# A change to a kernel

A Trainium2 kernel in raw Bass. Each change is traced through the code before it is run; then its result is given, and at the end why.

## The inputs

From the reference program:

~~~python
D_MODEL = 2048
BATCH = 1
SEQ = 512
DEPTH = 2
N_MIXERS = 2
ROPE_THETA = 500000.0
NORM_EPS = 1e-6
BLOCK = 128
POS_OFFSET_MAX = 1024
NEG_INF = -1e30
MLA_HEADS = 16
MLA_Q_RANK = 512
MLA_KV_RANK = 512
MLA_NOPE = 128
MLA_ROPE = 64
MLA_V = 128
MLA_WIDTH = MLA_HEADS * MLA_V
MLA_IN = MLA_Q_RANK + MLA_KV_RANK + MLA_ROPE + MLA_WIDTH
SWA_Q_HEADS = 32
SWA_KV_HEADS = 4
SWA_GROUP = SWA_Q_HEADS // SWA_KV_HEADS
SWA_HEAD_DIM = 64
SWA_WINDOW = 128
SWA_ROPE_DIM = SWA_HEAD_DIM // 4
SWA_WIDTH = SWA_Q_HEADS * SWA_HEAD_DIM
SWA_KV_WIDTH = SWA_KV_HEADS * SWA_HEAD_DIM
SWA_IN = SWA_WIDTH + 2 * SWA_KV_WIDTH + SWA_WIDTH
N_MLA = (DEPTH + 1) // 2
N_SWA = DEPTH // 2
DEPTH_2 = 1
CHUNK = 64
D_MIX = D_MODEL
SB_WIDTH = D_MIX // 2
LRU_WIDTH = D_MIX - SB_WIDTH
SB_HEAD_DIM = 128
SB_HEADS = SB_WIDTH // SB_HEAD_DIM
LRU_BLOCKS = 8
LRU_BLOCK_DIM = LRU_WIDTH // LRU_BLOCKS
CONV_WIDTH = 4
LRU_C = 8.0
Q_BLOCK = 128
EPS = 1e-6
D_IN = 4 * SB_WIDTH + 2 * LRU_WIDTH
def setup_inputs(seed=0):
    out = dict(first_inputs(seed))
    for name, value in second_inputs(seed + 1).items():
        if name != "x":
            out[name + "_2"] = value
    return out
def setup_inputs(seed=0):
    import zlib
    import numpy as np
    out = dict(_drawn_inputs(seed))
    spreads = {}
    factors = {'layer_norm': 3.785,
     'mla_q_norm': 8.0,
     'mla_kv_norm': 7.579,
     'swa_sinks': 6.419,
     'norm_gain_2': 5.326,
     'q_norm_gain_2': 8.0,
     'k_norm_gain_2': 8.0,
     'conv_b_2': 9.647,
     'lru_b_a_2': 64.0,
     'lru_b_x_2': 64.0}
    for name, (base, spread) in spreads.items():
        noise = np.random.default_rng([zlib.crc32(name.encode()), seed]).standard_normal(out[name].shape)
        drawn = base * np.exp(spread * noise) if base else spread * noise
        out[name] = __import__('jax').numpy.asarray(drawn.astype(out[name].dtype))
    for name, factor in factors.items():
        out[name] = (out[name] * factor).astype(out[name].dtype)
    return out
~~~

## The kernel

This version passes the check below. Parts that the changes do not touch are left out, as marked.

~~~python
from contextlib import ExitStack
import numpy as np
import concourse.bass as bass
from concourse import mybir
from concourse.alu_op_type import AluOpType as ALU
F32 = mybir.dt.float32
F32R = mybir.dt.float32r
I32 = mybir.dt.int32
ACT = mybir.ActivationFunctionType
AX = mybir.AxisListType
P = 128
S = 512
D = 2048
KC = D // P
# ... lines 15 to 30 left out
RAW, SPLIT, PIECES = 2, 8, 4
PIECE = 512
PHASES = {"load": (1, 0, 0), "in": (1, 1, 9), "mla": (H1 + 1, H1, 2), "y1": (1, 0, 0), "out1": (KC // 2, KC // 2, 2),
# ... lines 34 to 37 left out
PARAM = {}
# ... lines 39 to 48 left out
NCON = CONST["causal"].stop
NPARAM = columns(PARAM, [("g1", KC), ("g2", KC), ("gf", KC), ("g3", KC), ("gq", RC), ("gkv", RC), ("gq3", 1),
# ... lines 51 to 59 left out
        for phase, (bodies, _, _) in PHASES.items():
# ... lines 61 to 67 left out
class Queue:
    def __init__(self, eng, me, sems, steps, learn=None):
        self.eng, self.me, self.sems, self.steps, self.learn = eng, me, sems, steps, learn
        self.names, self.at, self.skipped, self.name = [], 0, 0, None
    def body(self, phase, i, full=True):
# ... lines 73 to 76 left out
    def after(self, step, body=None, phase=None):
        if self.learn is None:
            self.eng.wait_ge(self.sems[step[0]],
                             self.steps.value(phase or self.name, step, self.i if body is None else body))
    def mark(self, ins, step, rest=False):
        if self.learn is not None:
            if self.full:
                self.learn.setdefault(self.name, {}).setdefault(self.me, []).append(step)
            ins.then_inc(self.sems[self.me], 1)
            return
        at = self.names.index(step)
        assert at >= self.at, (self.name, self.me, step, self.names[self.at:])
        done = len(self.names) if rest else at + 1
        ins.then_inc(self.sems[self.me], self.skipped + done - self.at)
        self.at, self.skipped = done, 0
def lin(const, per, i):
    return const + i * per if per and not (isinstance(i, int) and i == 0) else const
class Tile:
    def __init__(self, phase, i, k=0):
        at = 0
        for name, (_, units, tiles) in PHASES.items():
            if name == phase:
                break
            at += units * tiles
        self.phase, self.i, self.k = phase, i, k
        self.per, self.at = PHASES[phase][2], at + k
        if PHASES[phase][1] == 1:
            self.per = 0
        self.slot = self.at % RAW
        self.static_first = self.per == 0 or isinstance(i, int) and i == 0
    def loaded(self):
        return lin(16 * (self.at // RAW + 1), 16 * self.per // RAW, self.i)
    def piece_slot(self, p):
        return (PIECES * self.at + p) % SPLIT
    def count(self, p, back=0):
        return lin(PIECES * self.at + p + 1 - back, PIECES * self.per, self.i)
    def has(self, back):
        return self.at >= back or not self.static_first
def rope_frequencies(rot):
    return (np.float32(THETA) ** (-np.arange(0, rot, 2, dtype=np.float32) / np.float32(rot))).astype(np.float32)
def constants():
# ... lines 118 to 135 left out
    c[:, CONST["ones"]] = 1
# ... lines 137 to 145 left out
    c[:, CONST["eps"]] = EPS
    c[:, CONST["one"]] = 1
    return c
def build(nc, t, x, positions, sinks, params, consts, w, out, learn=None):
    steps = Steps(t)
    x_dram = nc.dram_tensor("x_feature_major", (KC, P, S), F32).ap()
    y_dram = nc.dram_tensor("y_feature_major", (KC, P, S), F32).ap()
    PT_STEP = 3 * P
    with ExitStack() as ctx:
        def sb(name, shape, dt=F32, scope=ctx):
            return scope.enter_context(nc.sbuf_tensor(name, shape, dt))
        act_hi, act_lo = sb("act_hi", [P, KC, S], F32R), sb("act_lo", [P, KC, S], F32R)
        raw = sb("raw", [P, RAW, PIECES * PIECE])
        w_hi, w_lo = sb("w_hi", [P, SPLIT, PIECE], F32R), sb("w_lo", [P, SPLIT, PIECE], F32R)
        con, par = sb("con", [P, NCON]), sb("par", [P, NPARAM])
        rstd = sb("rstd", [P, S])
        acc = sb("acc", [P, S])
        square = sb("square", [P, 2, S])
        root = sb("root", [P, S])
        pos_i, pos_f = root[0:1, :].bitcast(I32), rstd[0:1, :]
        sink_row = sb("sink_row", [1, H2])
        with ExitStack() as scope:
            xT = sb("xT", [P, KC, S], F32, scope)
# ... lines 169 to 174 stand in the diff
            cos, sin = sb("cos", [P, S], F32, scope), sb("sin", [P, S], F32, scope)
            y_out = sb("y_out", [P, 2, S], F32, scope)
            rstd_kv = sb("rstd_kv", [P, S], F32, scope)
# ... lines 178 to 181 left out
            turned = square[:, 1, :]
            kn, kn_hi, kn_lo = qr, sb("kn_hi", [P, S], F32R, scope), sb("kn_lo", [P, S], F32R, scope)
            vT = acc
# ... lines 185 to 187 left out
            gate, th = square[:, 0, :], root
            angle, turns, acc_q, acc_kv = kn, prob[:, 0:S], acc, prob[:, S:2 * S]
# ... lines 190 to 192 left out
        with ExitStack() as scope:
# ... lines 194 to 208 left out
            s_gate, s_spin, s_th = square[:, 0, :], square[:, 1, :], root
# ... lines 210 to 230 left out
        pp = [ctx.enter_context(nc.psum_tensor(f"pp{i}", [P, S], F32)) for i in range(2)]
        ps = [ctx.enter_context(nc.psum_tensor(f"ps{i}", [P, S], F32)) for i in range(3)]
        pt = [ctx.enter_context(nc.psum_tensor(f"pt{i}", [P, S], F32)) for i in range(2)]
        po = ctx.enter_context(nc.psum_tensor("po", [P, S], F32))
        def sem(name):
            return ctx.enter_context(nc.semaphore(name))
# ... lines 237 to 245 left out
        def c(name, n=None):
            s = CONST[name]
            return con[:, s] if n is None else con[:, s.start + n:s.start + n + 1]
# ... lines 249 to 251 left out
        def g(name, n):
            return par[:, PARAM[name].start + n:PARAM[name].start + n + 1]
# ... lines 254 to 256 left out
            if tile.phase == "mla" and k == 1:
# ... lines 258 to 274 left out
        def load_tile(eng, tile):
            if tile.has(RAW):
                eng.wait_ge(s_lo, tile.count(0, back=PIECES * (RAW - 1) + 1))
# ... lines 278 to 281 left out
            if tile.phase == "mla" and tile.k == 1:
# ... lines 283 to 289 left out
        def hi(q, tile, p):
            if p == 0:
                q.eng.wait_ge(s_raw[tile.slot], tile.loaded())
                if tile.phase == "mla" and tile.k == 1:
# ... lines 294 to 297 left out
        def lo(q, tile, p):
            q.eng.wait_ge(s_hi, tile.count(p))
            s = tile.piece_slot(p)
            q.eng.tensor_tensor(split(w_lo, s), raw_piece(tile, p), split(w_hi, s).bitcast(F32),
                                ALU.subtract).then_inc(s_lo, 1)
        def multiply(q, tile, p, psum, a_hi, a_lo, chunk, start, stop, before=lambda chunk: None):
            q.eng.wait_ge(s_lo, tile.count(p))
            s = tile.piece_slot(p)
            for n in range(PIECE // P):
                before(chunk + n)
                wh, wl = w_hi[:, s, n * P:(n + 1) * P], w_lo[:, s, n * P:(n + 1) * P]
                ah, al = a_hi[:, chunk + n, :], a_lo[:, chunk + n, :]
                q.eng.matmul(psum[:, :], wh, ah, start=start and n == 0, stop=False)
                q.eng.matmul(psum[:, :], wh, al, start=False, stop=False)
                last = q.eng.matmul(psum[:, :], wl, ah, start=False, stop=stop and n == PIECE // P - 1)
            last.then_inc(s_used, 1)
        def multiply_tile(q, tile, psum, before=lambda chunk: None):
            for p in range(PIECES):
                multiply(q, tile, p, psum, act_hi, act_lo, 4 * p, p == 0, p == PIECES - 1, before)
        def multiplied(q, tile, p=PIECES - 1):
            q.eng.wait_ge(s_used, tile.count(p))
        def copy_hi(q, out, in_, step, scale=1.0):
            q.mark(q.eng.activation(out, in_, ACT.Copy if isinstance(scale, float) else ACT.Identity, scale=scale), step)
# ... lines 321 to 326 left out
        every = [("mla", "out1"), ("swa", "out2"), ("stick", "out3")]
        def loop(eng, a, b):
            return eng.Fori(a, b)
        def sync_program(eng):
            q = Queue(eng, "S", sems, steps, learn)
# ... lines 332 to 334 left out
            eng.dma_start(par[:, :], params).then_inc(s_const, 16)
# ... lines 336 to 343 left out
            spill(q, "x", 0)
            for k in range(2, 9):
                load_tile(eng, Tile("in", 0, k))
            attention_dmas(q, "mla", "out1", 0)
            output_dmas(q, 1, "kv")
            if LAYERS > 1:
                q.body("norm2", 0)
                load_tile(eng, Tile("kv", 0, 1))
                spill(q, "lo", 1)
# ... lines 353 to 355 left out
                q.after(f"A.hi{KC - 1}")
                eng.dma_start(s_con[:, :], consts[:, NCON:NCON + NSCON]).then_inc(s_scon, 16)
                eng.dma_start(s_pos_i, positions).then_inc(s_pos, 16)
                attention_dmas(q, "swa", "out2", 0)
                output_dmas(q, 2, "stick")
# ... lines 361 to 367 stand in the diff
                eng.dma_start(d_con[:, :], consts[:, CONST["strict"].start:CONST["strict01"].stop]).then_inc(s_dcon, 16)
                stick_dmas(q)
                output_dmas(q, 3, None)
        def spill(q, step, n):
            for part in range(4):
                q.after(f"V.{step}{4 * part + 3}")
                q.eng.dma_start(x_dram[4 * part:4 * part + 4].rearrange("c p s -> p c s"),
                                xT[:, 4 * part:4 * part + 4, :]).then_inc(s_spill, 16)
        def store_y(q, phase, body, tile_at, stored):
            q.after("V.y", body=body, phase=phase)
            q.eng.dma_start(y_dram[tile_at], (y_out if phase == "mla" else s_y)[:, 0, :]).then_inc(s_ystore, 16)
        def attention_dmas(q, phase, after, stored):
            units, tiles = PHASES[phase][1:]
# ... lines 381 to 393 left out
        def stick_dmas(q):
            units = PHASES["stick"][1]
            def lru_weights(i):
                if not (isinstance(i, int) and i == 0):
                    q.after("V.w_lo", body=i - 1, phase="stick")
                for n, name in enumerate(("lru_w_a_2", "lru_w_x_2")):
                    q.eng.dma_start(d_w[:, n, :], w[name][bass.ds(i, 1)].rearrange("o i j -> (o i) j")).then_inc(s_lru, 16)
# ... lines 401 to 411 left out
                        load_tile(q.eng, Tile("stick", i, k))
# ... lines 413 to 416 left out
                    load_tile(q.eng, Tile("stick", i, k))
# ... lines 418 to 425 left out
        def output_dmas(q, n, after):
# ... lines 427 to 429 left out
            q.eng.wait_ge(s_ystore, 16 + 16 * sum(YTILES[:n]))
# ... lines 431 to 434 left out
            q.eng.dma_start(xT[:, 0:2, :], x_dram[0:2].rearrange("c p s -> p c s")).then_inc(s_xfirst, 16)
            q.eng.dma_start(xT[:, 2:KC, :], x_dram[2:KC].rearrange("c p s -> p c s")).then_inc(s_xload, 16)
# ... lines 437 to 450 left out
        def store_out(q, i):
            for k in range(2):
                q.eng.wait_ge(s_copied[k], lin(1, 1, i))
                q.eng.dma_start(out.rearrange("(b p) d -> p b d", p=P)[:, :, bass.ds((i * 2 + k) * P, P)],
                                out_tok[:, k, :, :]).then_inc(s_out, 16)
# ... lines 456 to 468 left out
        def norm_T(q, phase, step, source, psum, signal):
            q.after(source, phase=phase)
            q.mark(q.eng.matmul(psum[:, :], c("ones"), acc[:, :], start=True, stop=True), signal)
# ... lines 472 to 480 left out
        def boundary_A(q, j, gain, src):
            copy_hi(q, act_hi[:, j, :], src[:, j, :], f"hi{j}", g(gain, j))
            if j >= 2:
                q.after(f"G.sum{j - 2}")
            q.mark(q.eng.activation(square[:, j % 2, :], src[:, j, :], ACT.Square), f"sq{j}")
        def boundary_V(q, j, gain, src):
            q.after(f"A.hi{j}")
            q.mark(q.eng.scalar_tensor_tensor(act_lo[:, j, :], src[:, j, :], g(gain, j), act_hi[:, j, :].bitcast(F32),
                                                ALU.mult, ALU.subtract), f"lo{j}")
# ... lines 490 to 523 left out
        def load_G(q):
            q.body("load", 0)
            for j in range(KC):
                sum_G(q, j, j == 0, acc[:, :], f"A.sq{j}")
        def sum_G(q, j, first, into, source, slot=None):
            q.after(source)
            s = square[:, j % 2, :]
            if not first:
                q.after(f"G.sum{j - 1}")
                q.mark(q.eng.tensor_tensor(into, into, s, ALU.add), f"sum{j}")
            else:
                q.mark(q.eng.tensor_copy(into, s), f"sum{j}")
# ... lines 536 to 541 stand in the diff
                else:
                    q.after(f"V.x{KC - 2 + k}", phase="load", body=0)
                multiply_tile(q, Tile("in", 0, k), pp[k % 2],
# ... lines 545 to 556 stand in the diff
            q.mark(m, "rq_tok")
        def rms_A(q, psum, width, source, step, out):
            q.after(source)
# ... lines 560 to 570 stand in the diff
                    if k >= 2:
                        q.after(f"G.sum{k - 2}")
                    q.mark(q.eng.activation(square[:, k % 2, :], c_raw[:, k % 2, :], ACT.Square), f"sq{k}")
                if k in (2, 4):
# ... lines 575 to 578 left out
            copy_hi(q, qr_hi[:, :], qr[:, :], "kt_hi")
            rms_A(q, ps[1], R1, "T.norms", "root_q", root_q)
            rms_A(q, ps[2], R1, "T.norms", "root_kv", root[:, :])
            q.after("V.kr")
# ... lines 583 to 595 stand in the diff
                if k == 0:
                    q.eng.wait_ge(s_spill, 64)
                    q.after(f"A.sq{KC - 1}", phase="load")
                    q.after(f"V.lo{KC - 1}", phase="load")
                dst = c_raw[:, k % 2, :] if k < KROPE else qr[:, :]
                q.mark(q.eng.tensor_tensor(dst, pp[k % 2][:, :], rstd[:, :], ALU.mult), f"ev{k}")
                if k < KROPE:
                    q.after(f"A.hi{k}")
                    gain = g("gq", k) if k < RC else g("gkv", k - RC)
                    q.mark(q.eng.scalar_tensor_tensor(c_lo[:, k, :], c_raw[:, k % 2, :], gain,
                                                        c_hi[:, k, :].bitcast(F32), ALU.mult, ALU.subtract), f"lo{k}")
                if k == 1:
                    q.after("T.pos", phase="load")
                if k in (1, 3):
                    angle_V(q, k // 2, pt[0][:, :], c("freq", 0), (angle[:, :], turns)[k // 2], root[:, :])
            q.after("A.kt_hi")
            sub_lo(q, qr_lo[:, :], qr[:, :], qr_hi[:, :], "kt_lo")
            q.after(f"G.sum{KROPE - 1}")
            rope_V(q, qr, pt[1], "T.turn", "k")
# ... lines 615 to 617 left out
            q.mark(q.eng.reciprocal(rstd_q, root_q), "rq")
            q.after("A.root_kv")
            q.mark(q.eng.reciprocal(rstd_kv[:, :], root[:, :]), "rkv")
            q.after("T.rq_tok")
            q.mark(q.eng.tensor_scalar(q_scale[:, :], pt[0][:, :].rearrange("p (b n) -> p b n", n=P)[:, :, 0],
                                         SCALE1, None, ALU.mult), "scale")
            hidden = slice(PT_STEP * 3 + 2 * P, PT_STEP * 3 + 3 * P)
            q.mark(q.eng.memset(pT_hi[:, hidden].bitcast(F32), 0.0), "z1")
            q.mark(q.eng.memset(pT_lo[:, hidden].bitcast(F32), 0.0), "z2")
# ... lines 627 to 632 left out
        def in_G(q):
            q.body("in", 0)
            q.after("T.norm")
            for k in range(KROPE):
                into = acc_q[:, :] if k < RC else acc_kv
                if k == RC:
                    q.after(f"G.sum{k - 1}")
                sum_G(q, k, k % RC == 0, into, f"A.sq{k}")
        OFF = [b * (b + 1) // 2 * P for b in range(NB)]
        SCORE = [ps[0][:, 0:256], ps[0][:, 256:512], ps[1][:, 0:384], ps[2][:, 0:512]]
        PT_BANK = [pt[0], pt[1], pt[0], pt[1]]
        QR, QN, KN, V = range(4)
# ... lines 645 to 648 left out
        def mla_T(q, i, proj, attn):
            q.body("mla", i, not isinstance(i, int))
            gate_tile, up = Tile("mla", i, 0), Tile("mla", i, 1)
            def gate_piece(p):
                if proj:
                    multiply(q, gate_tile, p, pp[0], act_hi, act_lo, 4 * p, p == 0, p == PIECES - 1)
            def up_piece(p, psum):
                if proj:
                    multiply(q, up, p, psum, *((c_hi, c_lo, 0) if p in (QR, QN) else (c_hi, c_lo, RC)), True, True)
            if attn:
                q.after("V.kn_lo", i - 1)
                q.after("V.qr_lo", i - 1)
                for b in reversed(range(NB)):
                    n = max(256, (b + 1) * P)
                    t_ = slice(b * P, (b + 1) * P)
                    products(q, SCORE[b][:, 0:n], (qn_hi[:, t_], qn_lo[:, t_]), (kn_hi[:, 0:n], kn_lo[:, 0:n]), True, False)
# ... lines 665 to 682 stand in the diff
                    if free:
                        q.after(free)
                    for j in range(b + 1):
# ... lines 686 to 689 left out
            gate_piece(2)
            turn(2, "V.v_lo")
            turn(1, "V.pt_lo3")
            gate_piece(3)
# ... lines 694 to 708 stand in the diff
                    q.after("V.y", i - 1)
                for j in range(NB):
                    first = min(j, 2) * P
# ... lines 712 to 714 left out
            if proj:
                q.after("V.qn_lo")
                up_piece(V, pp[0])
        def mla_A(q, i, proj, attn, nxt):
            q.body("mla", i, not isinstance(i, int))
            up = Tile("mla", i, 1)
            def up_hi(p):
                if proj:
                    hi(q, up, p)
            def next_hi(p):
                if nxt:
                    hi(q, nxt, p)
            if attn:
                for b in reversed(range(NB)):
                    w_ = (b + 1) * P
                    q.after("V.minus3" if b == 3 else "V.minus")
                    q.mark(q.eng.activation(prob[:, OFF[b]:OFF[b] + w_], SCORE[b][:, 0:w_], ACT.Exp,
                                              bias=minus[:, b:b + 1], scale=q_scale[:, b:b + 1],
# ... lines 733 to 735 left out
            if attn:
                q.after("T.vt")
                copy_hi(q, v_hi[:, :], pt[0][:, :], "v_hi")
            up_hi(2)
            up_hi(3)
            def turned_hi(b):
                if attn:
                    q.after(f"T.t{b}")
# ... lines 744 to 768 left out
            gate_tile, up = Tile("mla", i, 0), Tile("mla", i, 1)
# ... lines 770 to 820 left out
                q.mark(q.eng.tensor_copy(qr[:, :], pp[1][:, :]), "qr_ev")
# ... lines 822 to 846 left out
        def pipelined(q, body, phase, after, lookahead=True):
# ... lines 848 to 899 left out
        def output_A(q, n, after):
            phase, units = f"out{n}", PHASES[f"out{n}"][1]
            def unit(i, first, nxt):
                q.body(phase, i, not isinstance(i, int))
                for k in range(2):
                    t_ = Tile(phase, i, 1) if k == 0 else nxt
                    if t_:
                        for p in range(PIECES):
                            hi(q, t_, p)
                    if n < LAYERS:
                        q.after(f"V.x{k}")
                        if not first:
                            q.after(f"G.sum{k}", i - 1)
                        q.mark(q.eng.activation(square[:, k, :], xT[:, bass.ds(i * 2 + k, 1), :].rearrange("p o s -> p (o s)"), ACT.Square), f"sq{k}")
                    elif not first and k == 0:
                        tok(i - 1, 0)
                        tok(i - 1, 1)
            def tok(i, k):
# ... lines 918 to 920 left out
                q.eng.activation(out_tok[:, k, :, :], pt[k][:, :].rearrange("p (b n) -> p b n", n=P),
# ... lines 922 to 930 left out
        def output_V(q, n, after):
            phase, units = f"out{n}", PHASES[f"out{n}"][1]
            def unit(i, first, nxt):
                q.body(phase, i, not isinstance(i, int))
                for k in range(2):
                    t_ = Tile(phase, i, 1) if k == 0 else nxt
# ... lines 937 to 946 stand in the diff
                    q.mark(q.eng.tensor_tensor(dst, pp[k][:, :], old, ALU.add), f"x{k}")
            unit(0, True, Tile(phase, 1, 0))
            q.eng.wait_ge(s_xload, 16 * n)
# ... lines 950 to 952 left out
        def output_G(q, n):
            phase, units = f"out{n}", PHASES[f"out{n}"][1]
            if n == LAYERS:
                return
            def unit(i, first):
                q.body(phase, i, not isinstance(i, int))
                for k in range(2):
                    q.after(f"A.sq{k}")
                    if first and k == 0:
                        q.mark(q.eng.tensor_copy(acc[:, :], square[:, k, :]), "sum0")
                    else:
                        if k:
                            q.after("G.sum0")
                        else:
                            q.after("G.sum1", i - 1)
                        q.mark(q.eng.tensor_tensor(acc[:, :], acc[:, :], square[:, k, :], ALU.add), f"sum{k}")
# ... lines 969 to 971 left out
        def norm2_A(q):
            q.body("norm2", 0)
            q.after("V.x1", phase="out1", body=PHASES["out1"][0] - 1)
            q.eng.wait_ge(s_used, Tile("kv", 0, 0).count(0, back=1))
            for j in range(KC):
                copy_hi(q, act_hi[:, j, :], xT[:, j, :], f"hi{j}", g("g2", j))
        def norm2_V(q):
            q.body("norm2", 0)
            for j in range(KC):
                boundary_V(q, j, "g2", xT)
# ... lines 982 to 1106 left out
        def swa_T(q, i, proj, attn):
            q.body("swa", i, not isinstance(i, int))
            q_tile, gate_tile = Tile("swa", i, 0), Tile("swa", i, 1)
            def piece(tile, p, psum):
                if proj:
                    multiply(q, tile, p, psum, act_hi, act_lo, 4 * p, p == 0, p == PIECES - 1)
# ... lines 1113 to 1180 left out
        def swa_A(q, i, proj, attn, nxt):
# ... lines 1182 to 1188 left out
            def weights(h, half):
                if attn:
                    q.after(f"V.minus{h}{half}")
                    for b in (2 * half, 2 * half + 1):
                        q.mark(q.eng.activation(s_prob[:, h, b * 2 * P:(b + 1) * 2 * P],
                                                  BANKS[h][half][:, b % 2 * 2 * P:(b % 2 + 1) * 2 * P], ACT.Exp,
                                                  bias=s_minus[:, h, b:b + 1], scale=s_q_scale[:, b:b + 1],
# ... lines 1196 to 1232 left out
        def swa_V(q, i, proj, attn, nxt):
# ... lines 1234 to 1238 left out
            def next_lo(p):
                if nxt:
                    lo(q, nxt, p)
            def maxima(h, half):
                if attn:
                    q.after(f"T.s{h}{half}")
                    bank = BANKS[h][half][:, :]
                    band = sc("band")[:, half * 2 * P:half * 2 * P + S]
                    q.mark(q.eng.tensor_tensor(bank, bank, band, ALU.add), f"mask{h}{half}")
                    q.after(f"V.mask{h}{half}")
                    d = s_top[:, h, 2 * half:2 * half + 2]
                    q.mark(q.eng.tensor_reduce(d, bank.rearrange("p (b k) -> p b k", b=2), AX.X, ALU.max), f"top{h}{half}")
                    q.after(f"V.top{h}{half}")
                    q.mark(q.eng.tensor_tensor(d, d, s_q_scale[:, 2 * half:2 * half + 2], ALU.mult), f"scaled{h}{half}")
                    q.after(f"V.scaled{h}{half}")
                    if h == 0 and half == 0:
                        q.after("G.sink", i)
                    q.mark(q.eng.tensor_scalar(s_minus[:, h, 2 * half:2 * half + 2], d, s_sink[:, h:h + 1], -1.0,
                                                 ALU.max, ALU.mult), f"minus{h}{half}")
            def normalise(h):
                if attn:
                    q.after(f"A.sink{h}")
                    q.mark(q.eng.tensor_tensor(s_total[:, h, :], s_total[:, h, :], s_sinkexp[:, h, :], ALU.add), f"sum{h}")
                    q.after(f"V.sum{h}")
                    q.mark(q.eng.reciprocal(s_inv[:, h, :], s_total[:, h, :]), f"inv{h}")
                    q.after(f"V.inv{h}")
                    for b in range(NB):
                        pr = s_prob[:, h, b * 2 * P:(b + 1) * 2 * P]
                        m = q.eng.tensor_scalar(pr, pr, s_inv[:, h, b:b + 1], 0.5, ALU.mult, ALU.mult)
                    q.mark(m, f"norm{h}")
# ... lines 1269 to 1272 left out
                    sub_lo(q, s_pT_lo[:, a:b], pt[half][:, a - half * S:b - half * S], s_pT_hi[:, a:b], f"pt_lo{h}{half}")
            if attn:
                multiplied(q, Tile("swa", i - 1, 1))
# ... lines 1276 to 1283 stand in the diff
                q.after("A.tanh")
# ... lines 1285 to 1296 stand in the diff
                q.mark(q.eng.tensor_copy(s_q[:, :], pp[0][:, :]), "q_ev")
            next_lo(1)
            if proj:
# ... lines 1300 to 1304 left out
            if proj:
                q.after("T.turn")
# ... lines 1307 to 1311 left out
                q.mark(q.eng.tensor_tensor(s_q_lo[:, :], s_spin, s_q_hi[:, :].bitcast(F32), ALU.subtract), "q_lo",
                       rest=not attn)
            next_lo(3)
            if attn:
                q.after("T.pv1")
                q.eng.wait_ge(s_ystore, lin(16 * H1, 16, i))
                q.mark(q.eng.tensor_tensor(s_y[:, 0, :], po[:, :], s_y[:, 1, :], ALU.mult), "y")
        def swa_G(q, i, proj, attn):
# ... lines 1320 to 1323 left out
            if isinstance(i, int) and i == 1:
                q.after("V.v_lo1", phase="kv", body=0)
                q.after("G.z2", phase="kv", body=0)
            else:
                q.after("T.s11", i - 1)
            for half, (dst, src) in enumerate(((pairk_hi, s_k_hi), (pairk_lo, s_k_lo))):
                m = q.eng.tensor_copy(dst[:, :], src[:, bass.ds(kv, 1), :].bitcast(F32).rearrange("p o s -> p (o s)"))
# ... lines 1331 to 1333 left out
            q.mark(q.eng.tensor_copy(s_sink[:, :], s_sinks[:, bass.ds((i - 1) * 2, 2)]), "sink")
            if not (isinstance(i, int) and i == 1):
                q.after("T.pv1", i - 1)
            for dst, src in ((pair_hi, s_v_hi), (pair_lo, s_v_lo)):
                for h in range(2):
                    m = q.eng.tensor_copy(dst[:, h, :, h * HD2:(h + 1) * HD2],
                                          src[:, :, bass.ds(kv * HD2, HD2)].bitcast(F32))
# ... lines 1341 to 1387 stand in the diff
                q.after(f"V.rate{n[0]}")
                n[0] += 1
            a = lambda name: par[:, PARAM[name]]
            v = q.eng
            step(v.tensor_scalar(d_half_a[:, :], a("b_a"), 0.5, None, ALU.mult))
            step(v.tensor_scalar(d_half_x[:, :], a("b_x"), 0.5, None, ALU.mult))
            step(v.tensor_scalar(d_gq[:, :], g("gq3", 0), SCALE3, None, ALU.mult))
            step(v.memset(d_x[:, 0:CONV - 1], 0.0))
            hidden = slice(PT_STEP * 3 + 2 * P, PT_STEP * 3 + 3 * P)
            step(v.memset(d_pT_hi[:, hidden].bitcast(F32), 0.0))
            step(v.memset(d_pT_lo[:, hidden].bitcast(F32), 0.0))
            q.after("A.exp")
            step(v.tensor_scalar(d_u[:, :], d_t[:, :], 2.0, None, ALU.add))
            step(v.reciprocal(d_z[:, :], d_u[:, :]))
            step(v.tensor_tensor(d_z[:, :], d_z[:, :], d_t[:, :], ALU.mult))
            step(v.tensor_tensor(d_z2[:, :], d_z[:, :], d_z[:, :], ALU.mult))
            step(v.tensor_scalar(d_t[:, :], d_z2[:, :], 1 / 19, None, ALU.mult))
            for m in range(17, 2, -2):
                step(v.scalar_tensor_tensor(d_t[:, :], d_t[:, :], 1 / m, d_z2[:, :], ALU.add, ALU.mult))
            step(v.scalar_tensor_tensor(d_t[:, :], d_t[:, :], 1.0, d_z[:, :], ALU.add, ALU.mult))
# ... lines 1408 to 1418 stand in the diff
            def piece(k, p, psum):
                if proj:
                    multiply(q, Tile("stick", i, k), p, psum, act_hi, act_lo, 4 * p, p == 0, p == PIECES - 1)
# ... lines 1422 to 1430 left out
            if attn:
# ... lines 1432 to 1435 left out
                                 True, True)
                q.mark(m, "z")
                q.after("V.v_ev", i - 1)
# ... lines 1439 to 1448 stand in the diff
            turn(3, None)
            piece(Q3, 1, pp[0])
            turn(2, None)
            turn(1, "V.pt_lo3")
            piece(Q3, 2, pp[0])
            turn(0, "V.pt_lo2")
            piece(Q3, 3, pp[0])
            if proj:
                q.after("V.w_lo")
                for n in range(2):
                    m = products(q, ps[n][:, :], (d_w_hi[:, n, :], d_w_lo[:, n, :]), (d_xc_hi[:, :], d_xc_lo[:, :]), True, True)
                q.mark(m, "lru")
                q.after("V.gl_ev")
            piece(K3, 0, pp[1])
            piece(K3, 1, pp[1])
# ... lines 1464 to 1475 left out
            piece(K3, 2, pp[1])
# ... lines 1477 to 1479 left out
            q.mark(q.eng.matmul(pt[0][:, :], c("ones"), d_sq, start=True, stop=True), "q_norm")
            piece(K3, 3, pp[1])
            q.after("V.q_ev")
# ... lines 1483 to 1491 stand in the diff
            q.after("V.v_ev")
            q.after("A.q_root")
            for b in range(NB):
                m = q.eng.transpose(pt[0][:, b * P:(b + 1) * P], d_v[:, b * P:(b + 1) * P], c("ident"))
            q.mark(m, "vt")
            piece(GS, 2, pp[1])
            piece(GS, 3, pp[1])
        def stick_A(q, i, proj, attn, nxt):
            q.body("stick", i, not isinstance(i, int))
            def hi_(k, *pieces):
                t_ = (nxt if k == 6 else Tile("stick", i, k)) if (proj or k == 6) else None
                if t_:
                    for p in pieces:
                        hi(q, t_, p)
            def turned_hi(b):
                if attn:
                    q.after(f"T.t{b}")
                    copy_hi(q, query_block(d_pT_hi, b), PT_BANK[b][:, 0:(b + 1) * P].rearrange("p (j n) -> p j n", n=P),
                            f"pt_hi{b}")
            def rms(psum, source, step, out):
                q.after(source)
                q.mark(q.eng.activation(out, psum[:, :], ACT.Sqrt, bias=c("eps", 0), scale=1.0 / HD3), step)
            if attn:
                q.after("V.gate")
                q.mark(q.eng.activation(d_th[:, :], d_gate, ACT.Tanh, scale=0.5), "tanh_s")
                q.after("T.z")
# ... lines 1518 to 1520 left out
                q.after(f"A.abs{NB - 1}")
                q.mark(q.eng.activation(d_abs[:, :], d_abs[:, :], ACT.Exp, scale=-1.0), "exp")
            if attn:
# ... lines 1524 to 1530 stand in the diff
                q.mark(q.eng.activation(d_prob[:, :], d_prob[:, :], ACT.Exp), "weights")
            if proj:
                q.after("V.conv3")
                copy_hi(q, d_xc_hi[:, :], d_xc[:, :], "xc_hi")
                q.eng.wait_ge(s_lru, lin(32, 32, i))
                copy_hi(q, d_w_hi[:, :, :], d_w[:, :, :], "w_hi")
            hi_(K3, 0)
            turned_hi(3)
            hi_(K3, 1)
            turned_hi(2)
            turned_hi(1)
            hi_(K3, 2)
            turned_hi(0)
            hi_(K3, 3)
            if proj:
                q.after("V.gl_ev")
                q.mark(q.eng.activation(d_thl[:, :], d_gl[:, :], ACT.Tanh, scale=0.5), "tanh_l")
                q.after("T.lru")
                q.mark(q.eng.activation(d_r[:, :], ps[0][:, :], ACT.Tanh, bias=d_half_a[:, bass.ds(i, 1)], scale=0.5), "tanh_r")
                q.mark(q.eng.activation(d_i[:, :], ps[1][:, :], ACT.Tanh, bias=d_half_x[:, bass.ds(i, 1)], scale=0.5), "tanh_i")
            hi_(V3, 0, 1)
            if proj:
                q.after("V.q_ev")
                q.mark(q.eng.activation(d_sq, d_q[:, :], ACT.Square), "q_sq")
                q.after("V.log_a")
                q.mark(q.eng.activation(d_a[:, :], d_r[:, :], ACT.Exp), "a")
                q.mark(q.eng.activation(d_thl[:, :], d_r[:, :], ACT.Tanh, scale=-1.0), "tanh_a")
                q.after("V.m2")
                q.mark(q.eng.activation(d_thl[:, :], d_thl[:, :], ACT.Sqrt), "m")
                rms(pt[0], "T.q_norm", "q_root", d_th[:, :])
            hi_(V3, 2, 3)
            if proj:
                q.after("V.qn")
                copy_hi(q, d_q_hi[:, :], d_q[:, :], "q_hi")
            hi_(GS, 0, 1)
# ... lines 1566 to 1578 left out
        def stick_V(q, i, proj, attn, nxt):
            q.body("stick", i, not isinstance(i, int))
            def lo_(k, *pieces):
                t_ = (nxt if k == 6 else Tile("stick", i, k)) if (proj or k == 6) else None
                if t_:
                    for p in pieces:
                        lo(q, t_, p)
            def col(name, k=0):
                return par[:, bass.ds(PARAM[name].start + k * H3 + i, 1)]
# ... lines 1588 to 1592 left out
            if attn:
                multiplied(q, Tile("stick", i - 1, GS))
                q.mark(q.eng.tensor_tensor(d_gate, pp[1][:, :], rstd[:, :], ALU.mult), "gate")
            if attn:
                lo_(GL, 0, 1)
# ... lines 1598 to 1604 left out
                for b in reversed(range(NB)):
                    if b == 1:
                        lo_(GL, 2, 3)
                    if b == 0:
                        lo_(Q3, 0)
# ... lines 1610 to 1617 left out
                    q.mark(q.eng.tensor_tensor_scan(d_abs[:, o][:, ::-1], d_log[:, o][:, ::-1], d_log[:, o][:, ::-1], 0.0,
                                                      ALU.add, ALU.max), f"after{b}")
                    q.after(f"V.after{b}")
                    q.mark(q.eng.tensor_tensor(d_prob[:, o], z, d_abs[:, o], ALU.subtract), f"log_w{b}")
# ... lines 1622 to 1628 stand in the diff
                multiplied(q, Tile("stick", i, XL))
                if attn:
                    q.after("V.conv3", i - 1)
                q.mark(q.eng.tensor_tensor(d_x[:, CONV - 1:], pp[0][:, :], rstd[:, :], ALU.mult), "xl_ev")
# ... lines 1633 to 1643 left out
            lo_(Q3, 3)
# ... lines 1645 to 1649 left out
            lo_(K3, 0)
            turned_lo(3)
            lo_(K3, 1)
            turned_lo(2)
            turned_lo(1)
            lo_(K3, 2)
            turned_lo(0)
            lo_(K3, 3)
            if proj:
                multiplied(q, Tile("stick", i, GL))
                q.mark(q.eng.tensor_tensor(d_gl[:, :], pp[1][:, :], rstd[:, :], ALU.mult), "gl_ev")
# ... lines 1661 to 1723 left out
        def _(eng):
            q = Queue(eng, "T", sems, steps, learn)
# ... lines 1726 to 1739 left out
            q = Queue(eng, "A", sems, steps, learn)
# ... lines 1741 to 1758 left out
            q = Queue(eng, "V", sems, steps, learn)
# ... lines 1760 to 1776 left out
        def _(eng):
            q = Queue(eng, "G", sems, steps, learn)
# ... lines 1779 to 1823 left out
~~~

## The check

Each version is built for the chip and then run in the instruction-level simulator with its race detector on. The run must end, and the outputs must be finite and agree with the reference within bounds. A version can fail by a data race, a semaphore race, a deadlock, NaN or inf, wrong values, a read of memory that it has not written, or a refusal by the build. The simulator fills memory that was never written with NaN and refuses most reads of bytes that still belong to an earlier tile. The race detector takes semaphore waits and drains, with what follows from them, as order. Queue order serves between TensorE's matmuls and transposes, except in the row-tile case below; on another engine it does not order a compute instruction's write after an earlier compute instruction's read, whatever the distance. It also counts as data races, when nothing orders them, two engines on one PSUM bank and 32-partition quadrant, reads included; two matmuls from different row tiles of one tiling mode into one bank and quadrant; and two Pool instructions in which different Q7 cores both read or both write the same 16 partitions, the cores being counted from each operand's start partition. A wait on an engine's compute instruction covers its earlier compute instructions. Most reads of SBUF or PSUM bytes last written under another tensor's name are refused, padding included.

## Change 1, to the kernel above

~~~diff
--- before.py
+++ after.py
@@ -169,6 +169,8 @@
             y_in = sb("y_in", [P, KC, S], F32, scope)
             x_tok = y_in
             out_tok = sb("out_tok", [P, 2, NB, P], F32, scope)
+            rstd_f, gains = sb("rstd_f", [P, S], F32, scope), sb("gains", [P, KC], F32, scope)
+        acc_b = out_tok[:, 0, :, :].rearrange("p b n -> p (b n)")
         x_tok = y_in[:, :, :].rearrange("p c s -> p (c s)").rearrange("p (b d) -> p b d", b=NB)
         with ExitStack() as scope:
             c_hi, c_lo = sb("c_hi", [P, 2 * RC, S], F32R, scope), sb("c_lo", [P, 2 * RC, S], F32R, scope)
@@ -361,7 +363,7 @@
             if LAYERS > 2:
                 q.body("norm3", 0)
                 load_tile(eng, Tile("stick", 0, 1))
-                spill(q, "x", 2)
+                spill(q, "lo", 2)
                 eng.wait_ge(s_spill, 192)
                 q.after(f"A.hi{KC - 1}")
                 q.after(f"V.lo{KC - 1}")
@@ -536,6 +538,8 @@
         KROPE = 2 * RC
         def in_T(q):
             q.body("in", 0)
+            def first_gate(p):
+                multiply(q, Tile("mla", 0, 0), p, pp[0], act_hi, act_lo, 4 * p, p == 0, False)
             for k in range(KROPE + 1):
                 if k >= 2:
                     q.after(f"V.ev{k - 2}")
@@ -545,12 +549,15 @@
                               (lambda ch: q.after(f"V.lo{ch}", phase="load", body=0)) if k == 0 else lambda ch: None)
                 if k == 0:
                     norm_T(q, "load", "n", f"G.sum{KC - 1}", ps[0], "norm")
+            q.after(f"G.sum{KROPE - 1}")
+            q.eng.matmul(ps[1][:, :], c("ones"), acc_q[:, :], start=True, stop=True)
+            q.mark(q.eng.matmul(ps[2][:, :], c("ones"), acc_kv, start=True, stop=True), "norms")
+            q.after(f"V.ev{KROPE}")
+            first_gate(0)
             q.after("V.kt_lo")
             q.eng.matmul(pt[1][:, :], rot_hi[:, :], qr_hi[:, :], start=True, stop=False)
             q.mark(q.eng.matmul(pt[1][:, :], rot_hi[:, :], qr_lo[:, :], start=False, stop=True), "turn")
-            q.after(f"G.sum{KROPE - 1}")
-            q.eng.matmul(ps[1][:, :], c("ones"), acc_q[:, :], start=True, stop=True)
-            q.mark(q.eng.matmul(ps[2][:, :], c("ones"), acc_kv, start=True, stop=True), "norms")
+            first_gate(1)
             q.after("V.rq")
             for b in range(NB):
                 m = q.eng.transpose(pt[0][:, b * P:(b + 1) * P], rstd_q[:, b * P:(b + 1) * P], c("ident"))
@@ -560,11 +567,12 @@
             q.mark(q.eng.activation(out, psum[:, :], ACT.Sqrt, bias=c("eps", 0), scale=1.0 / width), step)
         def in_A(q):
             q.body("in", 0)
-            rms_A(q, ps[0], D, "T.norm", "root", root[:, :])
             for k in range(KROPE + 1):
                 nxt = Tile("in", 0, k + 1) if k < KROPE else Tile("mla", 0, 0)
                 for p in range(PIECES):
                     hi(q, nxt, p)
+                if k == 0:
+                    rms_A(q, ps[0], D, "T.norm", "root", root[:, :])
                 q.after(f"V.ev{k}")
                 if k < KROPE:
                     copy_hi(q, c_hi[:, k, :], c_raw[:, k % 2, :], f"hi{k}", g("gq", k) if k < RC else g("gkv", k - RC))
@@ -583,13 +591,14 @@
             copy_hi(q, kr_hi[:, :], turned, "kr_hi")
         def in_V(q):
             q.body("in", 0)
-            q.after("A.root")
-            q.mark(q.eng.reciprocal(rstd[:, :], root[:, :]), "rstd")
-            q.after("V.rstd")
             for k in range(KROPE + 1):
                 nxt = Tile("in", 0, k + 1) if k < KROPE else Tile("mla", 0, 0)
                 for p in range(PIECES):
                     lo(q, nxt, p)
+                if k == 0:
+                    q.after("A.root")
+                    q.mark(q.eng.reciprocal(rstd[:, :], root[:, :]), "rstd")
+                    q.after("V.rstd")
                 multiplied(q, Tile("in", 0, k))
                 if k in (2, 3, 4, 5, 6, 7):
                     q.after(f"A.sq{k - 2}")
@@ -665,18 +674,16 @@
                     r = slice(P // 2, P)
                     m = products(q, SCORE[b][:, 0:n], (qr_hi[r, t_], qr_lo[r, t_]), (kr_hi[r, 0:n], kr_lo[r, 0:n]), False, True)
                     q.mark(m, f"s{b}")
-            if not (proj and attn):
+            if attn:
                 if proj:
-                    q.after("V.z2", body=0, phase="in")
-            else:
-                q.after("V.v", i - 1)
-            gate_piece(0)
+                    q.after("V.v", i - 1)
+                gate_piece(0)
             if attn:
                 q.after("V.v", i - 1)
                 for b in range(NB):
                     m = q.eng.transpose(pt[0][:, b * P:(b + 1) * P], vT[:, b * P:(b + 1) * P], c("ident"))
                 q.mark(m, "vt")
-            gate_piece(1)
+                gate_piece(1)
             def turn(b, free):
                 if attn:
                     q.after(f"V.norm{b}")
@@ -694,15 +701,18 @@
             turn(0, "V.pt_lo2")
             if attn and proj:
                 q.after("V.kn_ev", i - 1)
+            elif proj:
+                q.after("V.z2", body=0, phase="in")
             up_piece(QR, pp[1])
             if proj:
                 q.after("V.gate")
             up_piece(QN, pp[0])
             if proj:
+                q.after("V.qr_ev")
+                up_piece(KN, pp[1])
                 q.after("V.qt_lo")
                 q.eng.matmul(pt[1][:, :], rot_hi[:, :], qr_hi[:, :], start=True, stop=False)
                 q.mark(q.eng.matmul(pt[1][:, :], rot_hi[:, :], qr_lo[:, :], start=False, stop=True), "turn", rest=not attn)
-                up_piece(KN, pp[1])
             if attn:
                 q.after("V.pt_lo0")
                 if not isinstance(i, int) or i >= 2:
@@ -937,10 +947,14 @@
                     if t_:
                         for p in range(PIECES):
                             lo(q, t_, p)
-                    multiplied(q, Tile(phase, i, k))
                     if first and k == 0:
                         q.eng.wait_ge(s_xfirst, 16 * n)
                     old = xT[:, bass.ds(i * 2 + k, 1), :].rearrange("p o s -> p (o s)")
+                    if n == 3:
+                        q.mark(q.eng.scalar_tensor_tensor(old, old, par[:, bass.ds(PARAM["gf"].start + i * 2 + k, 1)],
+                                                          rstd_f[:, :], ALU.mult, ALU.mult), f"old{k}")
+                        q.after(f"V.old{k}")
+                    multiplied(q, Tile(phase, i, k))
                     if n == LAYERS and not first:
                         q.eng.wait_ge(s_turned[k], i)
                     dst = x_new[:, k, :] if n == LAYERS else old
@@ -1276,8 +1290,9 @@
                 q.mark(q.eng.tensor_tensor(s_gate, pp[1][:, :], rstd[:, :], ALU.mult), "gate")
             maxima(0, 0)
             maxima(0, 1)
+            maxima(1, 0)
+            normalise(0)
             this_lo(0)
-            maxima(1, 0)
             this_lo(1)
             maxima(1, 1)
             if attn:
@@ -1285,12 +1300,11 @@
                 if not isinstance(i, int) or i >= 2:
                     q.after("V.y", i - 1)
                 q.mark(q.eng.scalar_tensor_tensor(s_y[:, 1, :], s_th[:, :], 1.0, s_gate, ALU.add, ALU.mult), "silu")
-            normalise(0)
             this_lo(2)
             this_lo(3)
-            normalise(1)
             turned_lo(0, 0)
             turned_lo(0, 1)
+            normalise(1)
             next_lo(0)
             if proj:
                 multiplied(q, q_tile)
@@ -1341,47 +1355,52 @@
             q.mark(m, "pair")
         def norm3_T(q):
             q.body("norm3", 0)
+            multiply_tile(q, Tile("stick", 0, XL), pp[0], lambda ch: q.after(f"V.lo{ch}"))
             q.after("G.sum1", phase="out2", body=PHASES["out2"][0] - 1)
             q.mark(q.eng.matmul(ps[0][:, :], c("ones"), acc[:, :], start=True, stop=True), "norm")
-            multiply_tile(q, Tile("stick", 0, 0), pp[0], lambda ch: q.after(f"V.lo{ch}"))
-            for p in range(2):
-                multiply(q, Tile("stick", 0, GL), p, pp[1], act_hi, act_lo, 4 * p, p == 0, False)
-            norm_T(q, "norm3", "n", f"G.sum{KC - 1}", ps[0], "norm_b")
+            multiply(q, Tile("stick", 0, GL), 0, pp[1], act_hi, act_lo, 0, True, False)
+            multiply(q, Tile("stick", 0, GL), 1, pp[1], act_hi, act_lo, 4, False, False)
+            q.after(f"G.sum{KC - 1}")
+            q.mark(q.eng.matmul(ps[1][:, :], c("ones"), acc_b, start=True, stop=True), "norm_b")
+            multiply(q, Tile("stick", 0, GL), 2, pp[1], act_hi, act_lo, 8, False, False)
+            multiply(q, Tile("stick", 0, GL), 3, pp[1], act_hi, act_lo, 12, False, True)
         def norm3_A(q):
             q.body("norm3", 0)
-            rms_A(q, ps[0], D, "T.norm", "root", root[:, :])
+            q.after("V.gains")
             q.eng.wait_ge(s_used, Tile("stick", 0, 0).count(0, back=1))
             for j in range(KC):
-                q.after(f"V.x{j}")
-                boundary_A(q, j, "g3", xT)
-                if j == 11:
-                    for p in range(2):
+                copy_hi(q, act_hi[:, j, :], xT[:, j, :], f"hi{j}", gains[:, j:j + 1])
+                if j >= 2:
+                    q.after(f"G.sum{j - 2}")
+                else:
+                    q.after(f"G.sum{j}", phase="out2", body=PHASES["out2"][0] - 1)
+                q.mark(q.eng.activation(square[:, j % 2, :], xT[:, j, :], ACT.Square, scale=g("gf", j)), f"sq{j}")
+                if j == 9:
+                    for p in range(PIECES):
                         hi(q, Tile("stick", 0, GL), p)
-            rms_A(q, ps[0], D, "T.norm_b", "root_b", root[:, :])
+            rms_A(q, ps[0], D, "T.norm", "root", root[:, :])
             q.eng.wait_ge(s_spill, 192)
             q.after(f"V.lo{KC - 1}")
             lam = par[:, PARAM["lam"]]
             q.mark(q.eng.activation(d_t[:, :], lam, ACT.Abs), "abs")
             q.after("A.abs")
             q.mark(q.eng.activation(d_t[:, :], d_t[:, :], ACT.Exp, scale=-1.0), "exp")
+            q.after("V.mean_b")
+            q.mark(q.eng.activation(root[:, :], rstd[:, :], ACT.Sqrt, bias=c("eps", 0), scale=1.0 / D), "root_b")
         def norm3_V(q):
             q.body("norm3", 0)
+            q.mark(q.eng.tensor_tensor(gains[:, :], par[:, PARAM["gf"]], par[:, PARAM["g3"]], ALU.mult), "gains")
+            q.after("V.gains")
+            for j in range(KC):
+                q.after(f"A.hi{j}")
+                q.mark(q.eng.scalar_tensor_tensor(act_lo[:, j, :], xT[:, j, :], gains[:, j:j + 1],
+                                                  act_hi[:, j, :].bitcast(F32), ALU.mult, ALU.subtract), f"lo{j}")
+                if j == 12:
+                    for p in range(PIECES):
+                        lo(q, Tile("stick", 0, GL), p)
             q.after("A.root")
-            q.mark(q.eng.reciprocal(rstd[:, :], root[:, :]), "rstd")
-            q.after("V.rstd")
-            for j in range(KC + 1):
-                if j < KC:
-                    q.mark(q.eng.scalar_tensor_tensor(xT[:, j, :], xT[:, j, :], g("gf", j), rstd[:, :], ALU.mult,
-                                                        ALU.mult), f"x{j}")
-                if j:
-                    boundary_V(q, j - 1, "g3", xT)
-                if j == 14:
-                    for p in range(2):
-                        lo(q, Tile("stick", 0, GL), p)
-            q.after("A.root_b")
-            q.mark(q.eng.reciprocal(rstd[:, :], root[:, :]), "rstd_b")
+            q.mark(q.eng.reciprocal(rstd_f[:, :], root[:, :]), "rstd")
             q.eng.wait_ge(s_spill, 192)
-            q.after(f"A.sq{KC - 1}")
             n = [0]
             def step(ins):
                 q.mark(ins, f"rate{n[0]}")
@@ -1408,11 +1427,17 @@
             step(v.tensor_scalar(d_u[:, :], a("lam"), -1.0, 0.0, ALU.mult, ALU.max))
             step(v.scalar_tensor_tensor(d_u[:, :], d_t[:, :], 2.0, d_u[:, :], ALU.mult, ALU.add))
             step(v.tensor_scalar(d_rate[:, :], d_u[:, :], -LRU_C / 2, None, ALU.mult))
+            q.after("T.norm_b")
+            q.after("V.rstd")
+            step(v.tensor_tensor(rstd[:, :], ps[1][:, :], rstd_f[:, :], ALU.mult))
+            q.mark(v.tensor_tensor(rstd[:, :], rstd[:, :], rstd_f[:, :], ALU.mult), "mean_b")
+            q.after("A.root_b")
+            step(v.reciprocal(rstd[:, :], root[:, :]))
+            q.mark(v.tensor_tensor(rstd[:, :], rstd[:, :], rstd_f[:, :], ALU.mult), "rstd_b")
         def norm3_G(q):
             q.body("norm3", 0)
-            q.after("T.norm")
             for j in range(KC):
-                sum_G(q, j, j == 0, acc[:, :], f"A.sq{j}")
+                sum_G(q, j, j == 0, acc_b, f"A.sq{j}")
         XL, GL, Q3, K3, V3, GS = range(6)
         def stick_T(q, i, proj, attn):
             q.body("stick", i, not isinstance(i, int))
@@ -1439,10 +1464,8 @@
                 for p in range(PIECES):
                     piece(XL, p, pp[0])
                 q.after("V.gate")
-                piece(GL, 0, pp[1])
-                piece(GL, 1, pp[1])
-            piece(GL, 2, pp[1])
-            piece(GL, 3, pp[1])
+                for p in range(PIECES):
+                    piece(GL, p, pp[1])
             if proj:
                 q.after("V.xl_ev")
             piece(Q3, 0, pp[0])
@@ -1483,9 +1506,9 @@
             piece(V3, 0, pp[0])
             piece(V3, 1, pp[0])
             piece(V3, 2, pp[0])
+            piece(V3, 3, pp[0])
             q.after("A.k_sq")
             q.mark(q.eng.matmul(pt[1][:, :], c("ones"), d_sq, start=True, stop=True), "k_norm")
-            piece(V3, 3, pp[0])
             q.after("V.k_ev")
             piece(GS, 0, pp[1])
             piece(GS, 1, pp[1])
@@ -1524,7 +1547,7 @@
                 hi_(GL, 0, 1)
                 q.after("A.exp")
                 q.mark(q.eng.activation(d_log[:, :], d_abs[:, :], ACT.Ln, bias=c("one", 0)), "ln")
-            hi_(GL, 2, 3)
+                hi_(GL, 2, 3)
             hi_(Q3, 0, 1, 2, 3)
             if attn:
                 q.after("V.masked0")
@@ -1622,7 +1645,6 @@
                     q.after(f"V.log_w{b}")
                     q.mark(q.eng.tensor_tensor(d_prob[:, diag], d_prob[:, diag], d_strict, ALU.add), f"masked{b}")
             else:
-                lo_(GL, 2, 3)
                 lo_(Q3, 0)
             lo_(Q3, 1, 2)
             if proj:
~~~

### Trace

**Step 1. Hunks in order.**
- Allocation: `rstd_f` (2048 B), `gains` (64 B) after `out_tok` in the `xT` scope; `acc_b` is a view of `out_tok[:, 0]`.
- Sync norm3: the spill waits `V.lo`, not `V.x`.
- in_T: "norms" moves earlier; mla gate pieces 0 and 1 go to `pp[0]`.
- in_A and in_V: root and rstd follow the tile 1 splits.
- mla_T: gate pieces 0 and 1 only with attn; `V.z2` moves; KN precedes "turn".
- output_V: for n == 3, `old` is scaled by `gf` and `rstd_f`.
- swa_V: `normalise` and `maxima` move.
- norm3: gains folded, the second norm derived from `acc_b`, four GL pieces.
- stick: GL only with attn; V3 piece 3 precedes `k_norm`; GL 2,3 splits move.

**Step 2. in_T, `pp[0]`.** The loop ends at k=8, evacuated from `pp[8 % 2]` = `pp[0]`. `q.after(f"V.ev{KROPE}")` is V.ev8, and `first_gate(0)` follows it. The weights of mla tile 0 are split at k=8 before ev8, so they exist. Piece 0 has start=True and piece 1 False. Body 0 has attn false, so it goes on with `gate_piece(2)` (start False) and `gate_piece(3)` (stop True). That is one group of 48 matmuls with no other `pp[0]` write between. `s_used` still rises in piece order 0,1,2,3.

**Step 3. Early norms, late root.** "norms" waits G.sum7, which needs A.sq7 and V.ev7. Tile 8 does not depend on it, so there is no cycle. `acc_q` and `acc_kv` are complete at sum7. In in_A, `hi` of tile 1 precedes root: it waits for its load and needs no rstd. V splits tile 1, then waits A.root. T finishes tile 0 and norm without V.ev0. Order holds.

**Step 4. mla_T.** The moved `V.z2` stands before `up_piece(QR, pp[1])`; V.ev7, the last read of `pp[1]`, is older. KN overwrites `pp[1]` after `q.after("V.qr_ev")`, whose instruction is the printed copy of `pp[1]`. Could V delay KN's lo until after T.turn? V's order lies in lines 770 to 846, left out. mla_A splits up pieces 2 and 3 before the turned blocks, so the A side is early. No cycle is shown.

**Step 5. swa_V.** `maxima(1,0)` now precedes `this_lo(0)`. The q tile's low halves come from `next_lo` of the previous body, so its pieces do not need `this_lo`. `normalise(0)` waits A.sink0 before `maxima(1,1)`. Whether A issues sink0 after the (1,1) weights is in lines left out. Nothing printed closes a cycle.

**Step 6. norm3 start.** `gains` reads only `par`. A waits V.gains; V's last out2 x is older on V, so xT is covered. act_hi is freed by `wait_ge(s_used, ...back=1)`. `square[:, 0]` and `[:, 1]` wait for out2's sum0 and sum1; from j=2 the wait is G.sum{j-2}. A middle trip, j=7, waits sum5, same slot 1. The last, j=15, waits sum13. G writes `acc_b`, so `acc` stays for T.norm and the dropped T.norm wait is not needed.

**Step 7. GL pieces.** A does all four at j=9. Their eight-slot positions are those of out2's last tile, already used. V does lo at j=12, after hi12, hence after A's GL splits. T runs XL, GL 0 and 1, norm_b, GL 2 and 3: start once, stop once. In stick body 0 the hi, lo and multiplications of GL are all gone together: `hi_(GL, 2, 3)` is indented under attn, `lo_(GL, 2, 3)` is deleted from else, and T's loop is under attn. With attn, V still has GL 0,1 and then 2,3 at b == 1. Counts agree.

**Step 8. Algebra.** Activations are x·gf·g3. `acc_b` sums (x·gf)². Multiplying `ps[1]` by `rstd_f` twice gives the squared sum of the normed x; sqrt with 1/D and eps, reciprocal, and another `rstd_f` give the right evacuation scale. The residual spilled is unnormed x, and output_V forms x·gf·rstd_f, chunk `i*2+k`. Unit 0 covers chunks 0 and 1, held by `s_xfirst`; later ones by `s_xload`. `q.after(f"V.old{k}")` orders the add.

**Step 9. Operands.** The VectorE product reads one PSUM tensor and one SBUF tensor, which is legal. Square takes a [P,1] scale, also legal. `ps[1]` is read after T.norm_b; T rewrites it at "lru" after V.w_lo, later on V.

**Step 10. Overlay at the tail of norm3.** V's d_ writes follow `wait_ge(s_spill, 192)`, whose spills wait V.lo15, and A.root, which is after A.sq15 on A. So xT's readers are covered for V. A's own `d_t` write comes after T.norm and V.lo15; V.lo15 waits A.hi15, one short of A.sq15. The old T.norm_b wait covered sq15. The gap matters only if the tiny `d_t` lies in xT's chunk 15, bytes 30 to 32 KiB of the scope. Its place is in lines left out.

**Step 11. Does `rstd_f` survive stick?** It is at 32+32+4 = 68 KiB in the scope, up to 70 KiB, and `acc_b` is at 64 to 66 KiB. Stick's scope shares the base. If d_ tensors reach 68 KiB, out3 would read foreign bytes; if early-written ones reach 64 KiB, `acc_b` would race. Lines 194 to 230 are left out, so this stays open. Its placement behind `out_tok` fits a stick scope that ends lower, but proves nothing.

**Step 12. `rstd` on VectorE.** The last write is `rstd_b`; the first reader is xl_ev in stick body 0. No semaphore on rstd_b is printed between them. The three Q3 lo operations intervene, each after a wait on A, and A.root_b covers only V.mean_b. The Trainium skill's VectorE page says that a same-engine read after write is stale when adjacent and that one intervening DVE op removes it. The check's wording excludes queue order for a write after a read at any distance; it is less plain for a read after a write. The risk is a real one, but not a certain fault.

**Step 13. V3 piece 3 before `k_norm`.** A issues `hi_(V3, 2, 3)` before `q_hi`. V's lo position is left out; if lo did not wait for k_norm, there is no cycle. `pt[1]` and `pp[0]` are distinct.

**Step 14. Weighing.** No printed line yields a certain fault. Most exposed is the new `rstd_f` read in out3: the write "rstd" in norm3 precedes it, but its survival rests on the unseen stick layout. Next is the unwaited rstd_b to xl_ev pair, which would show as a data race, then the A.sq15 to `d_t` gap. The semaphore counts, PSUM groups and algebra close. The forecast is a pass, with moderate confidence.

Verdict before the run: it passes the check (chance of passing: 59 in 100).

### Result

The version failed with a data race.

~~~text
RaceCondition: Single-core race (core 0)
READ(rstd) without proper synchronization with prior op WRITE(rstd) which is DVE instruction #1896, but this READ is only synchronized with DVE instructions through #1895.
Prior Instruction I-7045 : DVE TensorTensor wait:S[steps_vector]>=1424 out=[dt.float32@rstd_set:[[512, 128], [1, 512]]] in=[dt.float32@rstd_set:[[512, 128], [1, 512]], dt.float32@rstd_f_set:[[512, 128], [1, 512]]] op=AluOpType.mult  update:S[steps_vector]++1
Current Instruction I-7053 : DVE TensorTensor out=[dt.float32@d_x_set+3:[[515, 128], [1, 512]]] in=[dt.float32@pp0_set:[[512, 128], [1, 512]], dt.float32@rstd_set:[[512, 128], [1, 512]]] op=AluOpType.mult  update:S[steps_vector]+=23
~~~

## Trying a fix

Step 12 found this pair. I-7045, DVE instruction #1896, is the `rstd_b` product writing `rstd`; I-7053 is `xl_ev`, covered only through #1895. A repair can supply a wait on V.rstd_b; closing `norm3_V` with it covers every later reader on V.

~~~diff
--- before.py
+++ after.py
@@ -1435,4 +1435,5 @@
             step(v.reciprocal(rstd[:, :], root[:, :]))
             q.mark(v.tensor_tensor(rstd[:, :], rstd[:, :], rstd_f[:, :], ALU.mult), "rstd_b")
+            q.after("V.rstd_b")
         def norm3_G(q):
             q.body("norm3", 0)
~~~

The wait names a step that V has already issued and marked, so it cannot deadlock and adds no increment or memory. It stands before the first stick body, so `xl_ev` and later reads of `rstd` on V are covered. What remains is what the first fault may have hidden: whether `rstd_f` survives the stick tensors until out3, the overlay of `acc_b`, and the order of the moved pieces in left-out lines. Chance of passing: 68 in 100.

The patched version read memory that it had not written, or went out of bounds.

~~~text
RuntimeError: Attempt to read data for sbuf tensor rstd_f (id: 21) accessed memory that's potentially conflicting with
  - d_thl (line 156, 
~~~

### A second try, on top of the first

The first fault is gone: the run now gets past `xl_ev`, and one it hid shows. The message, cut after `d_thl`, refuses a read of `rstd_f` because that tensor overlaps `d_thl`. The change allocates `rstd_f` behind `gains` in the `xT` scope, likely the base that the stick tensors share. `norm3_V` reads it in time; stick then writes `d_thl`, and the added n == 3 product in `output_V` reads `rstd_f` again. A repair must end its life before stick or give it separate bytes. A longer-lived allocation costs 2 KiB under every scope, whose totals are unprinted. So `norm3_V` scales `xT` by `gf` and `rstd_f` once `act_lo` is done, the spill waits for those steps, and the late product goes. Folded gains and the derived second norm stay.

~~~diff
--- before.py
+++ after.py
@@ -364,5 +364,5 @@
                 q.body("norm3", 0)
                 load_tile(eng, Tile("stick", 0, 1))
-                spill(q, "lo", 2)
+                spill(q, "x", 2)
                 eng.wait_ge(s_spill, 192)
                 q.after(f"A.hi{KC - 1}")
@@ -951,8 +951,4 @@
                         q.eng.wait_ge(s_xfirst, 16 * n)
                     old = xT[:, bass.ds(i * 2 + k, 1), :].rearrange("p o s -> p (o s)")
-                    if n == 3:
-                        q.mark(q.eng.scalar_tensor_tensor(old, old, par[:, bass.ds(PARAM["gf"].start + i * 2 + k, 1)],
-                                                          rstd_f[:, :], ALU.mult, ALU.mult), f"old{k}")
-                        q.after(f"V.old{k}")
                     multiplied(q, Tile(phase, i, k))
                     if n == LAYERS and not first:
@@ -1401,4 +1397,8 @@
             q.after("A.root")
             q.mark(q.eng.reciprocal(rstd_f[:, :], root[:, :]), "rstd")
+            q.after("V.rstd")
+            for j in range(KC):
+                q.mark(q.eng.scalar_tensor_tensor(xT[:, j, :], xT[:, j, :], g("gf", j), rstd_f[:, :], ALU.mult, ALU.mult),
+                       f"x{j}")
             q.eng.wait_ge(s_spill, 192)
             n = [0]
~~~

No read of `rstd_f` remains after norm3. Each in-place write to `xT` follows A.root, behind every hi and square on A, and V.rstd, behind every lo on V. The four spills wait V.x3 to V.x15, and the waits for 192 still guard the stick overlay, so no cycle appears. The residual equals that of the original. Risk is left in out3, where a further hidden fault or value error could still show. Chance of passing: 87 in 100.

The patched version passed the check.

The run confirms both repairs together on the simulator; it was not run on a chip. The overlay is cured by ending `rstd_f`'s life in norm3. That gives up the unnormalised spill beside the `lo` steps, and puts sixteen `xT` products back into `norm3_V`. Folded gains and the derived norm stay. The last try's "behind `gains`" is false: `rstd_f` stands before it, behind `out_tok`. The shared base was a guess at left-out lines.

## Why change 1 failed

The rule comes from the check: waits and drains are order, and queue order serves only TensorE. The three Q3 `lo` pieces wait on `s_hi`, and XL's matmuls waited only for `lo` steps, so `s_used` does not bring the last product in. Before the change `rstd_b` preceded the rate steps, whose `q.after(f"V.rate{n[0]}")` waits covered it.

On a chip the VectorE page calls adjacent same-engine read-after-write unsafe, but measured that one intervening DVE op removes the staleness. Three stand here, so likely only the checker objects to this pair, and the first try's wait likely only satisfies the check.

The second fault falls under the check's refusal to read bytes last written under another tensor's name. The `xT` scope is closed before the stick tensors are made, so its bytes can be handed out again, and no wait preserves a value there. Before the change nothing from norm3 had to outlive stick in that scope: the residual was spilled already scaled. On a chip out3 would scale it by whatever stick left.

The trace in hindsight. Step 12 found the exact pair, write `rstd_b` and read `xl_ev`, and saw no wait. It then discounted it: the check's wording "is less plain for a read after a write". The check's words on other engines do name only a write after a read, but that grants a read after a write nothing: the check names waits and drains as order and lets queue order serve only on TensorE. The kernel's habit of following a write with `q.after("V.rstd")` pointed the same way. Intervening operations may excuse a chip, not the detector.

Step 14 compounded this by saying no printed line yields a certain fault. Its first suspect, the late read of `rstd_f`, was a fault too: it showed once the race was mended. Step 11 had its sums right, 32 + 32 + 4 = 68 KiB, and rightly left the question open, since the stick layout is not printed. `acc_b` stays at 64 KiB and passes.

Step 10's gap, `A.sq15` to the `d_t` write, was reported in no run. The patched version closes it: the spill now waits for V.x15, which follows A.root, and that write waits for the spill.

To carry over. When a block is moved to the end of a phase on VectorE, look for a wait that covers its last write before the next phase's first read. Under this check operations in between do not serve as that wait. When a read is moved to a later phase, check also that its tensor's bytes are not reused before it.
